# A change to a kernel

A Trainium2 kernel in raw Bass. Each change is traced through the code before it is run; then its result is given, and at the end why.

## The inputs

From the reference program:

~~~python
D_MODEL = 1024
BATCH = 1
SEQ = 256
DEPTH = 1
GLA_HEADS = 4
GLA_DK = 64
GLA_DV = 128
GLA_RANK = 16
GLA_TAU = 16.0
GLA_CHUNK = 64
MOBA_HEADS = 8
MOBA_HD = 64
MOBA_BLOCK = 256
MOBA_TOPK = 3
MOBA_QCHUNK = 64
ROPE_THETA = 10000.0
MIX_WIDTH = GLA_HEADS * GLA_DV + MOBA_HEADS * MOBA_HD
IN_SPLITS = (GLA_HEADS * GLA_DK, GLA_HEADS * GLA_DK, GLA_HEADS * GLA_DV, GLA_HEADS * GLA_DV,
             GLA_RANK, MOBA_HEADS * MOBA_HD, MOBA_HEADS * MOBA_HD, MOBA_HEADS * MOBA_HD)
IN_WIDTH = sum(IN_SPLITS)
PEER_HEADS = 8
PEER_NKEYS = 128
PEER_N = PEER_NKEYS * PEER_NKEYS
PEER_QDIM = 256
PEER_TOPK = 16
PEER_TOKCHUNK = 128
EPS = 1e-6
DEPTH_2 = 2
PLE_DIM = 256
BLOCK = 128
SB_HEADS = 8
SB_DIM = 64
SB_WIDTH = SB_HEADS * SB_DIM
HG_HEADS = 4
HG_DK = 128
HG_DV = 128
HG_QK = HG_HEADS * HG_DK
HG_V = HG_HEADS * HG_DV
HG_CHUNK = 64
AB_SPLITS = [SB_WIDTH] * 3 + [HG_QK] * 2 + [HG_V] * 2
AB_IN = sum(AB_SPLITS)
AB_OUT = SB_WIDTH + HG_V
SW_HEADS = 16
SW_KV_HEADS = 4
def setup_inputs(seed=0):
    out = dict(first_inputs(seed))
    for name, value in second_inputs(seed + 1).items():
        if name != "x":
            out[name + "_2"] = value
    return out
def setup_inputs(seed=0):
    import zlib
    import numpy as np
    out = dict(_drawn_inputs(seed))
    spreads = {}
    factors = {'gla_b_alpha': 2.838,
     'gla_out_norm_w': 4.944,
     'moba_q_norm_w': 8.0,
     'moba_k_norm_w': 8.0,
     'mix_scale': 5.554,
     'norm2_w': 25.589,
     'mix_norm_2': 3.925,
     'hg_out_norm_2': 7.07,
     'q_norm_2': 8.0,
     'k_norm_2': 8.0,
     'sinks_2': 64.0,
     'ffn_norm_2': 3.456,
     'ffn_conv_b_2': 3.612,
     'ple_norm_2': 64.0,
     'rel_bias_2': 4.992}
    for name, (base, spread) in spreads.items():
        noise = np.random.default_rng([zlib.crc32(name.encode()), seed]).standard_normal(out[name].shape)
        drawn = base * np.exp(spread * noise) if base else spread * noise
        out[name] = __import__('jax').numpy.asarray(drawn.astype(out[name].dtype))
    for name, factor in factors.items():
        out[name] = (out[name] * factor).astype(out[name].dtype)
    return out
~~~

## The kernel

This version passes the check below. Parts that the changes do not touch are left out, as marked.

~~~python
from contextlib import ExitStack
import numpy as np
import concourse.bass as bass
from concourse import mybir
F32 = mybir.dt.float32
F32R = mybir.dt.float32r
U32 = mybir.dt.uint32
ALU = mybir.AluOpType
ACT = mybir.ActivationFunctionType
AX = mybir.AxisListType.X
P = 128
D = 1024
S = 256
# ... lines 14 to 19 left out
PH, NKEYS, TOPK = 8, 128, 16
UNITS = TT * PH
# ... lines 22 to 25 left out
BANK = 512
PLAN = [("vecs", 1), ("norm0_0", 2), ("norm0_1", 2), ("win", 2), ("gr", 1), ("conv", 1), ("relb", 1),
# ... lines 28 to 32 left out
        ("norm2_1", 2), ("ab_0", 2), ("ab_1", 2), ("ab_2", 1), ("sb_T", 4), ("ab_2b", 1), ("sb_Z", 6), ("ab_3", 2),
# ... lines 34 to 47 left out
J, N = {}, {}
_at = 0
for _name, _n in PLAN:
    J[_name], N[_name] = _at, _n
    _at += _n
END = {k: J[k] + N[k] for k in J}
def tile_job(name, n, t):
    if name == "win":
        if n in (1, 5):
            return (J[f"win_{n}"], J[f"win_{n}b"])[t]
        return t + (J["win"] if n == 0 else J["win_2"] if n == 2 else J["win_3"] + 2 * (n - 3))
    if name in ("wout", "about", "cout"):
        return J[name + "_last"] if n == t == 1 else J[name] + 2 * t + n
    if name == "ab":
        return J[f"ab_{n}b"] if t and f"ab_{n}b" in J else J[f"ab_{n}"] + t
    if name.startswith("gate"):
        return (J[name + "_first"], J[name + "_mid"], J[name], J[name] + 1)[2 * t + n]
    if n == 2:
        return J["c_2b"] if t else J["c_2"]
    return J[name + "_first"] if n == t == 0 else J[name] + 2 * n + t - 1
# ... lines 68 to 71 left out
def shape_constants():
# ... lines 73 to 86 left out
    put("causal_add", np.concatenate([np.zeros((P, P)), np.where(t <= s, 0.0, NEG)], 1))
# ... lines 88 to 115 left out
def build(nc, a, out, at):
    ctx = ExitStack()
    with ctx:
        sems = {}
        def sem(name):
            if name not in sems:
                sems[name] = ctx.enter_context(nc.semaphore(name))
            return sems[name]
        def sb(name, shape, dt=F32):
            return ctx.enter_context(nc.sbuf_tensor(name, shape, dt))
# ... lines 126 to 130 left out
        def place(name, shape, col, dt=F32):
# ... lines 132 to 155 left out
        C = sb("consts", [P, sum(n for _, n in at.values())])
# ... lines 157 to 163 left out
        PS = ctx.enter_context(nc.psum_tensor("ps", [P, 8, BANK], F32))
        def const(name):
            o, n = at[name]
            return C[:, o:o + n]
        ident, cum, suf, incl, ones = (const(n) for n in ("ident", "cum", "suf", "incl", "ones"))
        causal_add = const("causal_add")
        zeros = causal_add[:, 0:P]
# ... lines 171 to 250 left out
        XP = PS[:, XP_BANK:XP_BANK + 2, :]
# ... lines 252 to 277 left out
        pe_done, evac_done = sem("pe_done"), sem("evac_done")
# ... lines 279 to 295 left out
        def halves(n):
            return (2 * n, 2 * n + 1)
# ... lines 298 to 312 left out
        PIECES += [x for n, c in enumerate(AB_ORDER) for x in chunk("ab", n, ((0, 1), (2, 3))[n % 2], ab_in, 512 * c)]
# ... lines 314 to 323 left out
        for name, n, h, src in PIECES:
# ... lines 325 to 342 left out
            else:
                w.used = (pe_done, tile_job(name, n // 2, 1) + 1)
# ... lines 345 to 348 left out
        def up_parts(j0, q):
            b, o = (j0 + 2 * q) % 8, UP_SUM[:, q, :].rearrange("p (g t) -> p g t", g=2)
            if b < 7:
                return [(o, PS[:, b:b + 2, :])]
            return [(o[:, g:g + 1, :], PS[:, (b + g) % 8:(b + g) % 8 + 1, :]) for g in range(2)]
# ... lines 354 to 359 left out
        def split_lo(eng, name, n):
            w = pieces[name, n]
            eng.wait_ge(raw_loaded[w.r], w.landed)
            eng.wait_ge(hi_ready[w.h], w.count)
            eng.tensor_tensor(w.lo[:, :], w.raw[:, :], w.hi[:, :].bitcast(F32), ALU.subtract).then_inc(lo_ready[w.h], 1)
# ... lines 365 to 371 left out
        def _(sp):
# ... lines 373 to 381 left out
            sp.dma_start(C[:, 0:P], a["c_small"][:, 0:P]).then_inc(sem("ident_loaded"), 16)
            for t in range(TT):
                sp.dma_start(X[:, t, :], a["x"][0, t * P:(t + 1) * P, :]).then_inc(sem(f"x_loaded{t}"), 16)
            for p in halves(0):
# ... lines 386 to 388 left out
            for p in halves(1):
                load("win", p)
            sp.dma_start(C[:, P:], a["c_small"][:, P:]).then_inc(sem("const_loaded"), 16)
# ... lines 392 to 407 left out
            for p in halves(0):
# ... lines 409 to 413 left out
            for p in halves(1):
# ... lines 415 to 426 left out
            sp.wait_ge(sem("rows_summed"), 4 * UNITS - 3)
            for p in halves(0):
                load("ab", p)
            sp.wait_ge(last_v_loaded[3], 16)
            for p in range(2, 14):
                load("ab", p)
            sp.wait_ge(sem("h_logf"), 1)
            sp.dma_start(SCR[:, 2048:2048 + 3 * P], a["c_levels"][:, 6 * P:9 * P]).then_inc(sem("spans_loaded"), 16)
            for p in halves(0):
# ... lines 436 to 438 left out
            for p in halves(1):
# ... lines 440 to 486 left out
        def _(pool):
            def split(name, n):
                w = pieces[name, n]
                pool.wait_ge(raw_loaded[w.r], w.landed)
                pool.wait_ge(hi_ready[w.h], w.count)
                for c0 in range(0, HALF, BANK):
                    c = slice(c0, c0 + BANK)
                    ins = pool.tensor_tensor(w.lo[:, c], w.raw[:, c], w.hi[:, c].bitcast(F32), ALU.subtract)
                ins.then_inc(lo_ready[w.h], 1)
# ... lines 496 to 505 left out
            for p in (*halves(1), *halves(3)):
# ... lines 507 to 512 left out
            for p in halves(0):
                split("wout", p)
            split("query", 1)
            pool.wait_ge(sem("n2w_loaded"), 16)
            pool.wait_ge(pe_done, END["norm1_0"])
            pool.tensor_tensor(XN[:, 0], XN[:, 0], N2W, ALU.mult).then_inc(sem("tokens_scaled"), 1)
            split("query", 2)
            def hold(s, value):
                pool.wait_ge(sem(s), value)
                if not isinstance(value, int):
                    pool.sem_inc(sem("gather_holds"))
            def gather(dst, table, q, n, loaded):
                nc.gpsimd.indirect_dma_start(
                    out=dst, out_offset=None, in_=table, in_offset=bass.IndirectOffsetOnAxis(ap=r_idx[:, q, n:n + 1], axis=0)
                ).then_inc(loaded, 16)
            def query_split(n):
                w = pieces["query", n]
                pool.wait_ge(hi_ready[w.h], w.count)
                pool.wait_ge(lo_ready[w.h], w.count)
            def first_pairs():
                pool.wait_ge(sem("idx_ready"), 1)
                for n in range(TOPK):
                    if n < 4:
                        query_split(n)
                    elif n == 4:
                        pool.wait_ge(*pieces["query", 0].used)
                    elif n in (6, 7, 8):
                        query_split((6, 7, 5)[n - 6])
                    elif n in (9, 11):
                        pool.wait_ge(*pieces["query", 6 if n == 9 else 7].used)
                    elif n == 13:
                        pool.wait_ge(pe_done, END["score_rest"])
                    gather(pair_buf[n], a["peer_uv"], 0, n, pair_loaded[n])
            def pairs(u, q, blocks=4):
                hold("idx_ready", u + 1)
                for b in range(blocks):
                    hold("rows_summed", u * 4 + (b - 3))
                    for n in range(4 * b, 4 * b + 4):
                        gather(pair_buf[n], a["peer_uv"], q, n, pair_loaded[n])
            first_pairs()
            pairs(1, 1)
            with pool.Fori(1, UNITS // 2 - 1) as i:
                pairs(i * 2, 0)
                pairs(i * 2 + 1, 1)
            pairs(UNITS - 2, 0)
            pairs(UNITS - 1, 1, 3)
            pool.wait_ge(sem("rows_summed"), 4 * UNITS - 4)
            for n in range(12, 16):
# ... lines 561 to 566 stand in the diff
                split("ab", p)
            pool.wait_ge(sem("h_sufexp"), 1)
            chunk_keys(hKST, hSF, 512, hKK)
            pool.wait_ge(sem("h_silu"), 2)
            gated_gain(HG_GAIN, proj_ab[:, :, 3072:3584])
            for l in range(2):
                for n in range(2, RING):
                    split(f"up{l}", n)
                def hidden(i, tiles):
                    for q in range(tiles):
                        pool.wait_ge(sem("silu_done"), i * RING + (FT * l + q + 1))
                        g, u = CT[:, q, 0:S], CT[:, q, S:2 * S]
                        hi = HHI[:, :, :].rearrange("p c t -> p (c t)")[:, bass.ds(i * (RING * S) + q * S, S)]
                        lo = HLO[:, :, :].rearrange("p c t -> p (c t)")[:, bass.ds(i * (RING * S) + q * S, S)]
                        pool.tensor_tensor(hi, g, u, ALU.mult).then_inc(sem("hidden_hi_ready"), 1)
                        pool.tensor_tensor(g, g, u, ALU.mult).then_inc(sem("hidden_full"), 1)
                        pool.wait_ge(sem("hidden_full"), i * RING + (FT * l + q + 1))
                        pool.wait_ge(sem("hidden_hi_ready"), i * RING + (FT * l + q + 1))
                        pool.tensor_tensor(lo, g, hi.bitcast(F32), ALU.subtract).then_inc(sem("hidden_ready"), 1)
                with pool.Fori(0, UP_BODIES) as i:
                    hidden(i, RING)
                hidden(UP_BODIES, FT % RING)
                for p in range(2):
                    split(f"gate{l}", p)
                split(f"gate{l}", 2)
                split(f"proj{l}", 0)
                if l == 0:
                    for p in range(0, 4, 2):
                        split("c", p)
                    pool.wait_ge(sem("att_max"), TT + 1)
                    split("cout", 0)
                    pool.wait_ge(evac_done, END["sw_O0"])
                    split("cout", 1)
                    pool.wait_ge(sem("att_max"), TT + 3)
                    split("cout", 2)
        @block.scalar
        def _(act):
            own = [0]
            def link(ins):
                own[0] += 1
                ins.then_inc(sem("act_chain"), 1)
                act.wait_ge(sem("act_chain"), own[0])
            root_no, rstd = [0], sem("root_done")
            def root(dst, src, n):
                root_no[0] += 1
                act.wait_ge(sem("sumsq_ready"), root_no[0])
                nc.scalar.activation(dst, src, ACT.Sqrt, bias=eps_col, scale=1.0 / n).then_inc(rstd, 1)
            def x_hi(j, col=None, pairs=PAIRS, jobs=(0, 1, 2, 3)):
                for n in jobs:
                    m = pairs[n]
                    act.wait_ge(pe_done, j + n + 1)
                    if col is None:
                        ins = act.copy(XHI[:, 2 * m:2 * m + 2, :], PS[:, (j + n) % 8, :].rearrange("p (c t) -> p c t", c=2))
                    for c in range(0 if col is None else 2):
                        f = 2 * m + c
                        ins = nc.scalar.activation(XHI[:, f, :], PS[:, (j + n) % 8, c * S:(c + 1) * S], ACT.Copy,
# ... lines 623 to 653 left out
            def norm_hi(k, t, parts=(0, 1)):
                for half in parts:
                    j = J[f"norm{k}_{t}"] + half
                    act.wait_ge(pe_done, j + 1)
                    for c in range(4):
                        f = 4 * half + c
                        col = NORM_COL[k] + f
                        ins = nc.scalar.activation(XHI[:, f, t * P:(t + 1) * P], PS[:, j % 8, c * P:(c + 1) * P], ACT.Copy,
                                                   scale=VEC[:, col:col + 1])
                    ins.then_inc(sem("norm_hi_ready"), 1)
            def split(name, n):
                split_hi(act, act.copy, name, n)
# ... lines 666 to 689 left out
            for p in halves(3):
                split("win", p)
            moba_root(0)
            for p in halves(4):
# ... lines 694 to 701 left out
            for p in halves(5):
                split("win", p)
            act.wait_ge(evac_done, tile_job("win", 4, 1) + 1)
# ... lines 705 to 718 left out
            def weights_out(j, t, u=None):
                for m in range(2 * (t + 1)):
# ... lines 721 to 723 left out
                    act.copy(dst, PS[:, (j + m) % 8, :].rearrange("p (b t) -> p b t", b=4)).then_inc(evac_done, 1)
            for p in halves(0):
# ... lines 726 to 730 left out
            def mixed(k, second):
# ... lines 732 to 735 left out
                if k:
                    root(SS[:, 16:24], SS[:, 8:16], GDV)
                    for p in halves(1):
                        split(second, p)
                x_hi(J[f"mix{k}"], MIX_COL[k], MIX_PAIRS[k], (2, 3))
                if not k:
                    for p in halves(1):
                        split(second, p)
            def residual_norm(k, name, between):
                sqrt_table()
                norm_root(k, 0, *(added(tile_job(name, n, 0)) for n in range(2)))
                norm_hi(k, 0)
                for piece in between:
                    split(*piece)
                norm_root(k, 1, *(added(tile_job(name, n, 1)) for n in range(2)))
                norm_hi(k, 1)
            mixed(0, "wout")
            residual_norm(1, "wout", [("query", 0), ("query", 1)])
            for n in range(2, 4):
                split("query", n)
            act.wait_ge(evac_done, J["subk_rest"])
            for m in range(3):
                j = J["subk_rest"] + m
                act.wait_ge(pe_done, j + 1)
                act.copy(SKT[:, 4 * m + 4:4 * m + 8, :], PS[:, j % 8, :].rearrange("p (b t) -> p b t", b=4)).then_inc(evac_done, 1)
            act.wait_ge(sem("head_done"), 2)
            act.copy(HEAD[:, 1], PS[:, J["query_0"] % 8, 0:2 * P]).then_inc(sem("head_copied"), 1)
            def query_cols(m):
                j = query_job(m)
                act.wait_ge(pe_done, j + 1)
                act.wait_ge(evac_done, j)
                if m == 0:
                    d, src = qT[:, 0:2, P:S], PS[:, j % 8, 2 * P:4 * P]
                else:
                    d, src = qT[:, 2 * m:2 * m + 2, :], PS[:, j % 8, :]
                act.copy(d, src.rearrange("p (c t) -> p c t", c=2)).then_inc(evac_done, 1)
            def gate_exp(u):
                act.wait_ge(sem("top_ready"), u + 1)
                nc.scalar.activation(r_e, r_e, ACT.Exp).then_inc(sem("gate_exp"), 1)
            def weights(u, q, b):
                act.wait_ge(sem("dots_done"), u * 4 + (b + 1))
                nc.scalar.activation(r_act[:, b % 2], r_dot[:, b % 2], ACT.Gelu).then_inc(sem("gelu_done"), 1)
                if b == 0:
                    act.wait_ge(sem("gates_ready"), u + 1)
                act.wait_ge(sem("gelu_done"), u * 4 + (b + 1))
                for k in range(4):
                    ins = nc.scalar.activation(r_wt[:, b % 2, k:k + 1], r_act[:, b % 2, k:k + 1], ACT.Copy,
                                               scale=r_gate[:, q, 4 * b + k:4 * b + k + 1])
                ins.then_inc(sem("weights_ready"), 1)
            def diag(u, b, wait=True):
                act.wait_ge(sem("weights_ready"), u * 4 + (b + 1))
                if wait:
                    act.wait_ge(sem("rows_summed"), u * 4 + (b - 3))
                for k in range(4):
                    ins = nc.scalar.activation(DIAG[b][:, k, :], ident, ACT.Copy, scale=r_wt[:, b % 2, k:k + 1])
                ins.then_inc(sem("diag_ready"), 1)
            def act_unit(u, q, last=False):
                if not last:
                    gate_exp(u + 1)
                for b in range(4):
# ... lines 796 to 801 stand in the diff
            for n in range(4, 8):
                split("query", n)
                query_cols(n - 2)
            weights(0, 0, 0)
            diag(0, 0, wait=False)
            query_cols(6)
            gate_exp(1)
            query_cols(7)
            for m in range(1, 8):
                j = score_job(m)
                act.wait_ge(pe_done, j + 1)
                act.wait_ge(evac_done, j)
                act.copy(SCORE[:, m * BANK:(m + 1) * BANK], PS[:, j % 8, :]).then_inc(evac_done, 1)
            for b in range(1, 4):
                weights(0, 0, b)
                diag(0, b, wait=False)
            act_unit(1, 1)
            with act.Fori(1, UNITS // 2 - 1) as i:
                act_unit(i * 2, 0)
                act_unit(i * 2 + 1, 1)
            norm_root(2, 0, added(J["peer_0"]), added(J["peer_0"] + 1))
# ... lines 823 to 831 stand in the diff
            norm_hi(2, 1)
            norm_root(2, 1, added(J["peer_1"]), added(J["peer_1"] + 1))
            for p in range(3, 10):
                split("ab", p)
            hq, hf, hg = proj_ab[:, :, 1536:2048], proj_ab[:, :, 2048:2560], proj_ab[:, :, 3072:3584]
            for n, (z, t) in enumerate(((ZL0, L0), (Z1, L1))):
                act.wait_ge(sem("sb_z"), 4 + 2 * n)
                nc.scalar.activation(t, z, ACT.Abs).then_inc(sem("sb_abs"), 1)
            for n, t in enumerate((L0, L1)):
                act.wait_ge(sem("sb_abs"), n + 1)
                nc.scalar.activation(t, t, ACT.Exp, scale=-1.0).then_inc(sem("sb_expabs"), 1)
            for n, t in enumerate((L0, L1)):
                act.wait_ge(sem("sb_expabs"), n + 1)
                nc.scalar.activation(t, t, ACT.Ln, bias=1.0).then_inc(sem("sb_log"), 1)
            for p in range(10, 12):
                split("ab", p)
            act.wait_ge(sem("h_abs"), 1)
            nc.scalar.activation(hKK, hf, ACT.Sigmoid, scale=-1.0).then_inc(sem("h_log"), 1)
            link(nc.scalar.activation(hLN, hLN, ACT.Exp, scale=-1.0))
            nc.scalar.activation(hLN, hLN, ACT.Ln, bias=1.0).then_inc(sem("h_log"), 1)
            for p in range(12, 14):
                split("ab", p)
            act.wait_ge(evac_done, END["ab_3"])
            nc.scalar.activation(hq, hq, ACT.Silu).then_inc(sem("h_silu"), 1)
            act.wait_ge(evac_done, END["sb_C"])
            nc.scalar.activation(Z0, Z0, ACT.Exp).then_inc(sem("sb_exp"), 1)
            nc.scalar.activation(Z1, Z1, ACT.Exp).then_inc(sem("sb_exp"), 1)
            act.wait_ge(evac_done, END["hg_B"])
            nc.scalar.activation(hT0, hBT, ACT.Exp).then_inc(sem("h_bexp"), 1)
            for n, L in enumerate(LEVELS[:3]):
                act.wait_ge(sem("h_rel"), n + 1)
                e = hE[n].rearrange("p (b i) -> p b i", i=2 * L)
                nc.scalar.activation(e[:, :, L:2 * L], e[:, :, L:2 * L], ACT.Exp).then_inc(sem("h_relexp"), 1)
                nc.scalar.activation(e[:, :, 0:L], e[:, :, 0:L], ACT.Exp, scale=-1.0).then_inc(sem("h_relexp"), 1)
            act.wait_ge(evac_done, END["hg_suf"])
            nc.scalar.activation(hSF, hSF, ACT.Exp).then_inc(sem("h_sufexp"), 1)
            for n in range(3, 6):
                for m in range(2):
                    j = J[f"hg_R{n}"] + m
                    act.wait_ge(pe_done, j + 1)
                    act.wait_ge(evac_done, j)
                    nc.scalar.activation(hE[n][:, m * BANK:(m + 1) * BANK], PS[:, j % 8, :], ACT.Exp).then_inc(evac_done, 1)
            act.wait_ge(evac_done, END["ab_6b"])
            nc.scalar.activation(hg, hg, ACT.Silu).then_inc(sem("h_silu"), 1)
            for p in halves(0):
                split("about", p)
            mixed(1, "about")
            def act_ffn(l, k, name):
                j0 = J[f"up{l}"]
                residual_norm(k, name, [(f"up{l}", 0), (f"up{l}", 1)])
                def up_copy(n):
                    p, t = n % 2, n // 2
                    act.wait_ge(sem("up_tokens_done"), 4 * l + n + 1)
                    act.copy(UP_TOKENS[:, (2 * p + t) * S:(2 * p + t + 1) * S],
                             PS[:, (j0 + 2 + 4 * t + p) % 8, 0:S]).then_inc(sem("up_copied"), 1)
# ... lines 887 to 892 left out
                def step(i, tiles, more):
# ... lines 894 to 896 left out
                    for q in range(tiles):
# ... lines 898 to 913 left out
                        for g in range(2):
                            ins = nc.scalar.activation(CT[:, q, g * S:(g + 1) * S], PS[:, (j0 + 2 * q + g) % 8, 0:S], ACT.Identity,
# ... lines 916 to 929 left out
            def gate_sigmoid(l, n, t):
                j = tile_job(f"gate{l}", n, t)
# ... lines 932 to 934 left out
                nc.scalar.activation(GATE[:, t, n * BANK:(n + 1) * BANK], PS[:, j % 8, :], ACT.Sigmoid,
# ... lines 936 to 971 left out
            def window_columns(j, n, dst):
                for m in range(n):
                    act.wait_ge(pe_done, j + m + 1)
                    act.wait_ge(evac_done, j + m)
                    act.copy(dst[:, 2 * m:2 * m + 2, :],
                             PS[:, (j + m) % 8, :].rearrange("p (c t) -> p c t", c=2)).then_inc(evac_done, 1)
            def window_key_pairs(j):
                for m in range(2):
                    act.wait_ge(pe_done, j + m + 1)
                    act.wait_ge(evac_done, j + m)
                    for par in range(2):
                        d = KZT[:, 4 * m:4 * m + 4, :].rearrange("p (c h) t -> p c h t", h=2)[:, :, par, :]
                        ins = nc.scalar.activation(d, PS[:, (j + m) % 8, :].rearrange("p (c t) -> p c t", c=2), ACT.Copy,
# ... lines 985 to 995 left out
            for p in halves(0):
# ... lines 997 to 1013 left out
        def _(v):
# ... lines 1015 to 1021 left out
            def bank(j):
                v.wait_ge(pe_done, j + 1)
                return PS[:, j % 8, :]
# ... lines 1025 to 1077 left out
            def norm_lo(k, t, parts=(0, 1)):
                v.wait_ge(evac_done, J[f"norm{k}_{t}"])
                for half in parts:
                    j = J[f"norm{k}_{t}"] + half
# ... lines 1082 to 1092 left out
            def evac_cols(name, n, dst, behind=None, order=None, between={}):
                for m in range(n):
                    for t in range(TT):
                        c = order[m] if order else m
                        j = tile_job(name, m, t)
# ... lines 1098 to 1100 left out
                    if m + 2 < n and (name, m + 2) not in (("win", 3), ("win", 5)):
                        for p in {"c": halves(m + 2)[1:], "ab": halves(m + 2)[:1], "win": halves(m + 2)}[name]:
                            split_lo(v, name, p)
# ... lines 1104 to 1110 left out
            def residual_norm(k, name, behind=None, last=None):
                for n in range(2):
                    residual(tile_job(name, n, 0), 0, n)
                norm_rstd(0)
                residual(tile_job(name, 0, 1), 1, 0)
                norm_lo(k, 0)
                if behind:
                    split_lo(v, *behind)
                residual(tile_job(name, 1, 1), 1, 1)
                norm_rstd(1)
                if last:
                    split_lo(v, *last)
# ... lines 1123 to 1127 left out
            for half in range(2):
                norm_lo(0, 0, (half,))
                split_lo(v, "win", half)
# ... lines 1131 to 1259 left out
            def last_splits():
                for p in halves(5):
                    split_lo(v, "win", p)
# ... lines 1263 to 1292 left out
            for p in halves(1):
                split_lo(v, "wout", p)
# ... lines 1295 to 1297 left out
            first = PS[:, J["score_first"] % 8, :]
# ... lines 1299 to 1392 left out
                    v.wait_ge(sem("gelu_done"), b - 1)
                for k in range(4):
                    dot(0, b, k, XN[:, 0].rearrange("p (m n) -> p m n", m=2))
            def vec_unit(u, q, finish=True, start=True):
                for b in range(4):
                    v.wait_ge(sem("gelu_done"), u * 4 + (b - 1))
                    for k in range(4):
                        n = 4 * b + k
                        dot(u, b, k)
                        if n < 7 and finish:
                            if n < 5:
                                route_stage(n + 9, u + 1, 1 - q)
                            if n >= 4:
                                route_stage(n + 10, u + 1, 1 - q)
                        if n >= 7 and start:
                            route_stage(n - 7, u + 2, q)
            route_stages(0, 0, range(17))
            split_lo(v, "query", 3)
            j = J["score"]
            v.wait_ge(evac_done, j)
            freed(nc.vector.tensor_copy(SCORE[:, 2 * P:BANK], bank(j)[:, 2 * P:]), j, wait=True)
            for n in range(4, 6):
                split_lo(v, "query", n)
            v.wait_ge(sem("tokens_scaled"), 1)
            first_dots(0)
            for n in range(6, 8):
                split_lo(v, "query", n)
            route_stages(1, 1, range(14))
            first_dots(1)
            route_stages(1, 1, range(14, 17))
            for b in range(2, 4):
                first_dots(b)
            v.wait_ge(evac_done, END["score_rest"])
            tokens_to_psum(0)
            route_stages(2, 0, range(9))
            vec_unit(1, 1)
            with v.Fori(1, PH // 2) as i:
                vec_unit(i * 2, 0)
                vec_unit(i * 2 + 1, 1)
            v.wait_ge(sem("dots_done"), 4 * PH)
            tokens_to_psum(1)
            with v.Fori(PH // 2, UNITS // 2 - 1) as i:
                vec_unit(i * 2, 0)
                vec_unit(i * 2 + 1, 1)
            for m in range(2):
                residual(J["peer_0"] + m, 0, m)
            norm_rstd(0)
# ... lines 1440 to 1447 stand in the diff
                step(nc.vector.scalar_tensor_tensor(out=X[:, 1, :], in0=pair_buf[12 + k][:, D:2 * D], scalar=r_wt[:, 1, k:k + 1],
                                                    in1=X[:, 1, :], op0=ALU.mult, op1=ALU.add), "rows_added")
            for m in range(2):
                residual(J["peer_1"] + m, 1, m)
            norm_lo(2, 1)
            norm_rstd(1)
            v.wait_ge(sem("norm_rstd"), rstd_no[0])
            hq, hf, hi, hg = (proj_ab[:, :, 1536 + 512 * n:2048 + 512 * n] for n in range(4))
            def h_abs():
                step(nc.vector.scalar_tensor_tensor(out=hLN, in0=hf, scalar=-1.0, in1=hf, op0=ALU.mult, op1=ALU.max), "h_abs")
            def h_log_f():
                v.wait_ge(sem("h_log"), 2)
                step(nc.vector.scalar_tensor_tensor(out=hf, in0=hf, scalar=0.0, in1=hLN, op0=ALU.min, op1=ALU.subtract), "h_logf")
            def level(n):
                L, e = LEVELS[n], hE[n]
                return (L, *(x.rearrange("p (b i) -> p b i", i=2 * L) for x in (hBT, e, hQT, hKT)))
            def relative(n):
                L, bt, e, _, _ = level(n)
                ref = bt[:, :, L - 1:L].broadcast_to([P, 4 * S // (2 * L), 2 * L])
                step(nc.vector.tensor_tensor(e, bt, ref, ALU.subtract), "h_rel")
            def operands(n):
                L, _, e, qv, kv = level(n)
                if n < 3:
                    v.wait_ge(sem("h_relexp"), 2 * n + 2)
                else:
                    v.wait_ge(evac_done, END[f"hg_R{n}"])
                step(nc.vector.tensor_tensor(e[:, :, L:2 * L], e[:, :, L:2 * L], qv[:, :, L:2 * L], ALU.mult), "h_lev", False)
                step(nc.vector.tensor_tensor(e[:, :, 0:L], e[:, :, 0:L], kv[:, :, 0:L], ALU.mult), "h_lev")
            v.wait_ge(sem("levels_loaded"), 16)
            def mask_level(n):
                v.wait_ge(evac_done, J[f"hg_L{n}"])
                for t in range(TT):
                    j = J[f"hg_L{n}"] + t
                    freed(nc.vector.copy_predicated(AT[:, t], bc(LEVEL_MASKS[:, n], 4, 1),
                                                    bank(j).rearrange("p (h n) -> p h n", h=4)), j, True)
            def sb_heads():
                transposed(J["sb_T"], 2, SQT)
                key_pairs(J["sb_T"] + 2, 2, KZT)
            def sb_logits():
                at_add = at["before_add"][0]
                for m in range(6):
                    j = J["sb_Z"] + m
                    heads, cols = (2, S) if m < 4 else (4, P)
                    add = bc(C[:, at_add:at_add + cols], heads, 1)
                    z, src = (x.rearrange("p (h t) -> p h t", h=heads) for x in (A[:, m * BANK:(m + 1) * BANK], bank(j)))
                    freed(nc.vector.scalar_tensor_tensor(out=z, in0=src, scalar=HD ** -0.5, in1=add, op0=ALU.mult, op1=ALU.add), j, True)
                    v.sem_inc(sem("sb_z"))
# ... lines 1495 to 1526 left out
            evac_cols("ab", 7, proj_ab, {2: h_gates, 5: h_log_f}, AB_ORDER,
# ... lines 1528 to 1553 left out
            split_lo(v, "about", 0)
            v.wait_ge(sem("gates_gained"), 2 * TT)
            head_norm(J["hg_O"], hg, XN[:, :, 512:1024], lambda: split_lo(v, "about", 1))
            x_lo(J["mix1"])
            for p in halves(1):
                split_lo(v, "about", p)
            def vec_ffn(l, k, name):
# ... lines 1561 to 1563 left out
                def conv(i, tiles, more):
                    for q in range(tiles):
# ... lines 1566 to 1575 left out
                        elif i or q:
                            split_lo(v, *more[RING * (i + 1) + q - 1])
# ... lines 1578 to 1580 left out
                        for tap in (1, 0):
# ... lines 1582 to 1584 left out
                            for g in range(2):
                                d = CT[:, q, g * S + n:(g + 1) * S]
                                ins = nc.vector.scalar_tensor_tensor(
                                    out=d, in0=PS[:, (j0 + 2 * q + g) % 8, 0:S - n],
# ... lines 1589 to 1597 left out
                split_lo(v, f"down{l}", RING - 1)
                for n in range(RING, FP):
                    split_lo(v, f"down{l}", n)
            def ple_add(l, t):
                for m in range(2):
                    j = J[f"proj{l}_{t}"] + m
# ... lines 1604 to 1607 left out
            def vec_ple(l, k):
# ... lines 1609 to 1619 left out
                split_lo(v, f"gate{l}", 3)
                norm_lo(k, 1)
                ple_add(l, 0)
                if l == 0:
                    norm_rstd(0)
                    split_lo(v, "c", 1)
# ... lines 1626 to 1646 left out
            def window_columns(m, t):
                j = tile_job("c", m, t)
# ... lines 1649 to 1656 left out
            split_lo(v, "c", 3)
# ... lines 1658 to 1660 left out
            for p in halves(2):
                split_lo(v, "c", p)
# ... lines 1663 to 1697 left out
            split_lo(v, "cout", 3)
# ... lines 1699 to 1702 left out
        def _(pe):
            def bank(j):
                if j >= 8:
                    pe.wait_ge(evac_done, j - 7)
                return PS[:, j % 8, :]
            def spin(j, n, cols=S):
                b = bank(j)
                for _ in range(n):
                    pe.matmul(b[:, 0:cols], ident, C[:, 0:cols], start=True, stop=True)
# ... lines 1712 to 1716 left out
            def mixed_T(k, attended, recurrences):
                if k:
                    pe.wait_ge(evac_done, attended)
                for n, m in enumerate(MIX_PAIRS[k]):
                    if n == (2 if k else 0) and recurrences:
                        if k:
                            spin(J[f"mix{k}"] + n, 9)
# ... lines 1724 to 1728 left out
            def norm_T(k, t):
                xn = X if k in LATE else XN
                for half in range(2):
                    if k == 0:
                        pe.wait_ge(sem(f"x_loaded{t}"), 16)
                    elif k == 5:
                        pe.wait_ge(sem("ple_added"), 2 * t + half + 1)
                    elif k in LATE:
                        pe.wait_ge(evac_done, J[{2: "peer", 4: "down0", 7: "down1"}[k] + f"_{t}"] + half + 1)
                    else:
                        xn_no[t] += 1
                        pe.wait_ge(xn_ready[t], xn_no[t])
                    transposes(J[f"norm{k}_{t}"] + half, [xn[:, t, (4 * half + c) * P:(4 * half + c + 1) * P] for c in range(4)])
            def product(o, x, w, first, last):
                pe.matmul(o, x[0], w[0], start=first, stop=False)
                pe.matmul(o, x[0], w[1], start=False, stop=False)
                return pe.matmul(o, x[1], w[0], start=False, stop=last)
# ... lines 1746 to 1754 left out
            def dense_tile(name, n, t, x_ready=(None, None), between=None, parts=(0, 1)):
                j = tile_job(name, n, t)
                b = bank(j) if 0 in parts else PS[:, j % 8, :]
                for half in parts:
                    if half and between:
                        between()
                    if x_ready[half] is not None:
                        pe.wait_ge(evac_done, x_ready[half])
                    hi, lo = split_weights(name, 2 * n + half, 4)
                    for c in range(4):
                        f = 4 * half + c
                        ins = product(b, xs(f, slice(t * P, (t + 1) * P)), (hi[:, c, :], lo[:, c, :]), f == 0, f == KC - 1)
                if 1 in parts:
                    ins.then_inc(pe_done, 1)
            def normed(k, t):
                return J[f"norm{k}_{t}"] + 1, J[f"norm{k}_{t}"] + 2
            def dense_chunk(name, n):
                for t in range(TT):
                    dense_tile(name, n, t)
            def residual_dense(name, k, ready, behind=None, between=None, behind_norm=None, idle=0):
                if between:
                    dense_tile(name, 0, 0, ready, parts=(0,))
                    between()
                    dense_tile(name, 1, 0, parts=(0,))
                    dense_tile(name, 0, 0, ready, parts=(1,))
                    dense_tile(name, 1, 0, parts=(1,))
                else:
                    dense_tile(name, 0, 0, ready)
                    dense_tile(name, 1, 0)
                dense_tile(name, 0, 1)
                norm_T(k, 0)
                dense_tile(name, 1, 1)
                if behind:
                    behind()
                spin(J[f"norm{k}_1"], idle)
                norm_T(k, 1)
# ... lines 1791 to 1794 left out
            pe.transpose(PS[:, J["vecs"], 0:72], VROW[0:72, :], ident[0:72, 0:72]).then_inc(pe_done, 1)
            for t in range(TT):
                norm_T(0, t)
            spin(J["win"], 8, P)
            for t in range(TT):
                dense_tile("win", 0, t, normed(0, t))
# ... lines 1801 to 1812 left out
            dense_tile("win", 1, 0)
# ... lines 1814 to 1818 left out
            dense_tile("win", 1, 1)
# ... lines 1820 to 1842 left out
            def outputs(j, count, values, queries):
                pe.wait_ge(sem("state_ready"), count + 1)
                for t in range(TT):
                    b = bank(j + t)
                    for h in range(4):
                        o = b[:, h * P:(h + 1) * P]
                        pe.matmul(o, AT[:, t, h, :], values(t, h), start=True, stop=False, skip_group_check=True)
                        for par in range(2):
                            c = 2 * t + par
                            if c:
                                ins = pe.matmul(o[par * CH:(par + 1) * CH, :], queries(t, h, par), ST[:, c - 1, h, :],
                                                start=False, stop=True, skip_group_check=True)
# ... lines 1855 to 1890 left out
            dense_tile("win", 5, 0)
# ... lines 1892 to 1895 left out
            dense_tile("win", 5, 1)
# ... lines 1897 to 1908 left out
            spin(J["mb_O0"], 5)
# ... lines 1910 to 1913 left out
            spin(J["mix0"], 3)
            mixed_T(0, END["mb_O1"], 1)
            spin(J["wout"], 3)
# ... lines 1917 to 1926 left out
            def head_columns(t, j):
                pe.wait_ge(sem("head_copied"), t + 1)
                for q in range(2):
                    ins = pe.transpose(PS[:, j % 8, (2 + q) * P:(3 + q) * P], HEAD[:, t, q * P:(q + 1) * P], ident)
# ... lines 1931 to 1937 left out
            b = PS[:, J["score_first"] % 8, :]
# ... lines 1939 to 1949 left out
                    for c in range(KC):
                        ins = product(b[:, q * S:(q + 1) * S], (hi[:, c, w0:w0 + P], lo[:, c, w0:w0 + P]), xs(c, slice(0, S)),
                                      c == 0, c == KC - 1)
                ins.then_inc(pe_done, 1)
            def scores(m):
                t, h0 = m // 4, (m % 4) * 2
                pe.wait_ge(evac_done, query_job(h0 + 1) + 1)
                b = bank(score_job(m))
                for n in range(0 if m else 2, 4):
                    u = 2 * h0 + n
                    ins = pe.matmul(b[:, n * P:(n + 1) * P], qT[:, u, t * P:(t + 1) * P], SKT[:, u, :], start=True, stop=True)
                ins.then_inc(pe_done, 1)
            queries(1)
            head_columns(1, J["query_0"]).then_inc(pe_done, 1)
            queries(2)
            scores(0)
            for m in range(3, 8):
                queries(m)
            for m in range(1, 8):
                scores(m)
            def sum_rows(u, t, last=False):
                for b in range(3 if last else 4):
                    if last and b == 2:
                        for _ in range(4):
                            for acc in accs:
                                pe.matmul(acc[:, 0:S], zeros, C[:, 0:S], start=False, stop=False, skip_group_check=True)
                    pe.wait_ge(sem("diag_ready"), u * 4 + (b + 1))
                    for k in range(4):
                        n = 4 * b + k
                        rows = pair_buf[n][:, D:2 * D]
                        for m in range(2):
                            ins = pe.matmul(PS[:, (J[f"peer_{t}"] + m) % 8, :], DIAG[b][:, k, :],
                                            rows[:, m * BANK:(m + 1) * BANK], start=False, stop=False, skip_group_check=True)
                    ins.then_inc(sem("rows_summed"), 1)
            for t in range(TT):
                accs = [bank(J[f"peer_{t}"] + m) for m in range(2)]
                for acc in accs:
                    pe.matmul(acc, zeros, C[:, 0:BANK], start=True, stop=False, skip_group_check=True)
                for u in range(0 if t else 2):
                    sum_rows(u, t)
                with pe.Fori(PH // 2 if t else 1, (t + 1) * PH // 2 - t) as i:
                    sum_rows(i * 2, t)
                    sum_rows(i * 2 + 1, t)
                if t:
                    norm_T(2, 0)
                    sum_rows(UNITS - 2, t)
# ... lines 1996 to 2002 stand in the diff
            pe.wait_ge(evac_done, END["ab_1"])
            qk_T(J["sb_T"], columns(proj_ab, 0, 8))
            dense_tile("ab", 2, 1)
            pe.wait_ge(evac_done, END["sb_T"])
            for m in range(4):
                b = bank(J["sb_Z"] + m)
                for n in range(2):
                    h = 2 * m + n
                    ins = pe.matmul(b[:, n * S:(n + 1) * S], KZT[:, h, 0:P], SQT[:, h // 2, :], start=True, stop=True)
                ins.then_inc(pe_done, 1)
            for m in range(2):
                b = bank(J["sb_Z"] + 4 + m)
                for n in range(4):
                    h = 4 * m + n
                    ins = pe.matmul(b[:, n * P:(n + 1) * P], KZT[:, h, P:S], SQT[:, h // 2, P:S], start=True, stop=True)
                ins.then_inc(pe_done, 1)
            for n in range(3, 5):
                dense_chunk("ab", n)
            dense_tile("ab", 5, 0)
            pe.wait_ge(sem("sb_plus"), 2)
            for m in range(4):
                b = bank(J["sb_C"] + m)
                pe.matmul(b, incl, SP_BANKS[m], start=True, stop=False, skip_group_check=True)
                pe.matmul(b.rearrange("p (h t) -> p h t", h=2)[:, :, P:S], ones, L1[:, 2 * m:2 * m + 2, :],
                          start=False, stop=True, skip_group_check=True).then_inc(pe_done, 1)
            for m in range(2):
                b = bank(J["sb_C"] + 4 + m)
                pe.matmul(b, incl, SP_BANKS[4 + m], start=True, stop=True).then_inc(pe_done, 1)
            dense_tile("ab", 5, 1)
            dense_tile("ab", 6, 0)
            pe.wait_ge(sem("h_logf"), 1)
            for m in range(2):
                b = bank(J["hg_B"] + m)
                for n in range(2):
                    for t in range(TT):
                        h = 2 * m + n
                        ins = pe.matmul(b[:, n * S + t * P:n * S + (t + 1) * P], proj_ab[:, t, 2048 + h * P:2048 + (h + 1) * P],
                                        cum, start=True, stop=True)
                ins.then_inc(pe_done, 1)
            pe.wait_ge(sem("h_silu"), 1)
            for m in range(2):
                transposes(J["hg_T"] + m, [proj_ab[:, t, 1536 + (2 * m + c) * P:1536 + (2 * m + c + 1) * P]
                                           for c in range(2) for t in range(TT)])
            for m in range(2):
                transposes(J["hg_T"] + 2 + m, [hKK[:, t, (2 * m + c) * P:(2 * m + c + 1) * P] for c in range(2) for t in range(TT)])
            dense_tile("ab", 6, 1)
# ... lines 2049 to 2088 left out
            spin(J["hg_L0"], 4)
# ... lines 2090 to 2096 left out
            spin(J["hg_L4"], 4)
# ... lines 2098 to 2102 left out
            spin(J["about"], 3)
            def up_tokens(l, p, t):
                hi, lo = split_weights(f"up{l}", p, KC)
                b = bank(J[f"up{l}"] + 2 + 4 * t + p)
                pe.wait_ge(evac_done, END[f"norm{(3, 6)[l]}_{t}"])
# ... lines 2108 to 2120 left out
            def ffn(l, k, ple):
                j0 = J[f"up{l}"]
                def up_tiles(i, tiles, first=0, inside=None):
                    for q in range(first, tiles):
# ... lines 2125 to 2127 left out
                        for g in range(2):
# ... lines 2129 to 2131 left out
                            b = PS[:, (j0 + 2 * q + g) % 8, :]
# ... lines 2133 to 2148 left out
                def down_tile(n, t):
# ... lines 2150 to 2152 left out
                    accs = [bank(J[f"down{l}_{t}"] + m) for m in range(2)]
# ... lines 2154 to 2170 left out
                norm_T(ple, 0)
                down_tile(FP - 1, 1)
            def ple(l, k):
                pe.wait_ge(sem("p_loaded"), 16 + 16 * l)
                transposes(J[f"pT{l}"], [PIN[:, l, t, c * P:(c + 1) * P] for c in range(2) for t in range(TT)])
                dense_tile(f"gate{l}", 0, 0, normed(k, 0))
                norm_T(k, 1)
                dense_tile(f"gate{l}", 1, 0)
                def proj(t):
# ... lines 2180 to 2182 left out
                    for m in range(2):
                        cols = slice(m * BANK, (m + 1) * BANK)
                        b = bank(J[f"proj{l}_{t}"] + m)
# ... lines 2186 to 2189 left out
                dense_tile(f"gate{l}", 0, 1, normed(k, 1))
                dense_tile(f"gate{l}", 1, 1)
                if l == 0:
                    norm_T(5, 0)
# ... lines 2194 to 2196 left out
            dense_tile("c", 0, 0, normed(5, 0), lambda: norm_T(5, 1))
            dense_tile("c", 0, 1, normed(5, 1))
# ... lines 2199 to 2202 left out
            dense_tile("c", 2, 0)
# ... lines 2204 to 2222 left out
            dense_tile("c", 2, 1, between=lambda: window_queries(0))
            window_logits(0)
            window_logits(1)
            spin(J["sw_P0"], 3)
            window_T(0)
            spin(J["sw_O0"], 2)
# ... lines 2229 to 2233 left out
            spin(J["sw_P2"], 3)
            window_T(2)
            window_out(1)
            spin(J["sw_P3"], 2)
# ... lines 2238 to 2267 left out
~~~

## The check

Each version is built for the chip and then run in the instruction-level simulator with its race detector on. The run must end, and the outputs must be finite and agree with the reference within bounds. A version can fail by a data race, a semaphore race, a deadlock, NaN or inf, wrong values, a read of memory that it has not written, or a refusal by the build. The simulator fills memory that was never written with NaN and refuses most reads of bytes that still belong to an earlier tile.

## Change 1, to the kernel above

~~~diff
--- before.py
+++ after.py
@@ -561,6 +561,8 @@
                 gather(pair_buf[n][:, 0:D], a["peer_u"][0], 1, n, pair_loaded[n])
             for n in range(12, 16):
                 gather(pair_buf[n][:, D:2 * D], a["peer_v"][0], 1, n, last_v_loaded[n - 12])
+            for p in halves(0):
+                split("ab", p)
             pool.wait_ge(sem("rows_summed"), 4 * UNITS - 1)
             pool.wait_ge(sem("rows_added"), 4)
             for p in (2, 3, 5, 7, 9, 11, 13):
@@ -796,6 +798,10 @@
                     weights(u, q, b)
                     if not (last and b == 3):
                         diag(u, b)
+                    if last and b == 2:
+                        act.wait_ge(sem("rows_summed"), 4 * UNITS - 2)
+                        for p in halves(0):
+                            split("ab", p)
             gate_exp(0)
             query_cols(1)
             query_cols(0)
@@ -823,9 +829,6 @@
             act_unit(UNITS - 2, 0)
             norm_hi(2, 0)
             act_unit(UNITS - 1, 1, last=True)
-            act.wait_ge(sem("rows_summed"), 4 * UNITS - 2)
-            for p in halves(0):
-                split("ab", p)
             sqrt_table()
             act.wait_ge(sem("rows_summed"), 4 * UNITS - 1)
             split("ab", 2)
@@ -1440,8 +1443,6 @@
             vec_unit(UNITS - 2, 0, start=False)
             norm_lo(2, 0)
             vec_unit(UNITS - 1, 1, finish=False, start=False)
-            for p in halves(0):
-                split_lo(v, "ab", p)
             v.wait_ge(sem("weights_ready"), 4 * UNITS)
             for k in range(4):
                 v.wait_ge(last_v_loaded[k], 16)
@@ -1996,7 +1997,11 @@
                     sum_rows(UNITS - 1, t, True)
                 for acc in accs:
                     pe.matmul(acc[:, 0:P], zeros, ident, start=False, stop=True, skip_group_check=True).then_inc(pe_done, 1)
-            dense_tile("ab", 0, 0, normed(2, 0), lambda: norm_T(2, 1))
+            spin(J["norm2_1"], 8)
+            dense_tile("ab", 0, 0, normed(2, 0), parts=(0,))
+            spin(J["norm2_1"], 8)
+            norm_T(2, 1)
+            dense_tile("ab", 0, 0, normed(2, 0), parts=(1,))
             dense_tile("ab", 0, 1, normed(2, 1))
             dense_chunk("ab", 1)
             dense_tile("ab", 2, 0)
~~~

### Trace

1. The hunks, in order.
 - Pool: after the last `peer_v` gathers, `split("ab", p)` for p = 0, 1. It touches `w.raw`, `w.hi`, `w.lo`, `raw_loaded`, `hi_ready` and `lo_ready`.
 - Scalar, `act_unit`: with `last and b == 2`, a wait on `rows_summed` of 4*UNITS-2, then `split("ab", 0..1)`.
 - Scalar, after the units: that same wait and those splits are removed.
 - Vector: `split_lo(v, "ab", p)` for p = 0, 1 is removed.
 - PE: `dense_tile("ab", 0, 0, ...)` is cut into part 0 and part 1 around `norm_T(2, 1)`, and two `spin(J["norm2_1"], 8)` are added. These write the PSUM bank of job `norm2_1`.

2. Scalar split: can it block itself? UNITS is TT*PH = 16, so the last unit is u = 15. At b = 2 ACT has already issued `diag(15, 2)`, and `diag_ready` reaches 63. The new wait asks for `rows_summed` of 62, which PE posts after block b = 1 of unit 15. That block needs `diag_ready` of 62, already posted. The raw data comes from SP, which loads after `rows_summed` of 4*UNITS-3 = 61. No part of this depends on a later ACT instruction, so there is no cycle. `weights(15, 3, 3)` only comes later.

3. Pool split: who produces its inputs, and is the order legal? `split` waits on `raw_loaded[w.r]` and `hi_ready[w.h]`, then posts `lo_ready[w.h]` once, as `split_lo` did. One increment moves from VectorE to Pool, so the count per piece is unchanged. All operands are SBUF pieces, so GpSimd's lack of PSUM access does not matter. The Pool wait before it is `rows_summed` of 60, and the gathers of 12..15 are issued first. `hi_ready` comes from ACT after 62, which needs no Pool instruction placed after the split. There is no deadlock here. Which bytes `w.lo` names is left out; the hi wait does imply that blocks 0 and 1 of unit 15 have been summed.

4. PE order inside the cut tile. Before, `dense_tile` with `between` ran half 0, then `norm_T(2, 1)`, then half 1. The new lines run the same sequence. For part 1, `b` is `PS[:, j % 8, :]`, the same bank, and `start` is `f == 0`, true only in part 0. `pe_done` is incremented under `if 1 in parts`, after the two norm jobs, so the numbering ("norm2_1" then "ab_0") holds. A spin posts nothing to `pe_done`. The cut alone changes nothing.

5. Does a spin's `start=True` harm the open accumulation of `ab_0`? By the Trainium skill's PSUM page, a first matmul clears only the bits of its own 2 KiB bank. `norm2_1` and `ab_0` are two jobs apart, hence in different banks. That question closes.

6. Which bank does the spin write, and what lives there? The PE code gives the job sequence: at t = 0 the two `pe_done` increments of `peer_0`; at t = 1 `norm_T(2, 0)`, two jobs, since its readers wait for `J["norm2_0"] + 1` and `+ 2`; then the two closings of `peer_1`; then `norm2_1`. With p = `J["peer_0"]`:
 - `peer_0` = p, p+1
 - `norm2_0` = p+2, p+3
 - `peer_1` = p+4, p+5
 - `norm2_1` = p+6, p+7
 These eight jobs cover all eight banks once each.

7. Where is `XP = PS[:, XP_BANK:XP_BANK + 2, :]`? `XP_BANK` itself is left out, but its value can be bounded. `tokens_to_psum(0)` runs while `peer_0` accumulates, so XP is not p, p+1. `tokens_to_psum(1)` is called after `dots_done` of 4*PH, and its contents serve units 8 to 15. In that time `peer_1` is accumulating in p+4, p+5, and `norm_T(2, 0)` transposes into p+2, p+3 before `sum_rows(UNITS - 2, t)`. Only banks p+6, p+7 are left. XP therefore occupies exactly the banks of `norm2_1`, and the spin writes its first bank, columns 0:256.

8. Does anything still read XP when the spin starts? The reader is `dot(u, b, k)` in `vec_unit(15, 1)`. The body of `dot` is left out; the calls in `first_dots` pass `XN[:, 0]` explicitly, before the tokens are put into PSUM, while those in `vec_unit` pass nothing, which fits the PSUM copy being the default. The last reads are the four dots of b = 3 in unit 15.

9. What has PE waited for before the first spin? In `sum_rows(15, 1, True)` the loop is `range(3 if last else 4)`, so b = 0, 1, 2. Its last wait is `diag_ready` of 15*4 + 3 = 63. That follows `weights_ready` of 63, then `gelu_done` of 63, then `dots_done` of 63: the dots of b = 2 are finished. The dots of b = 3 raise `dots_done` to 64, and PE waits on nothing that follows from it. Block 3's rows are added on VectorE, after `weights_ready` of 64. The closing `zeros, ident` matmuls have no wait.

10. Does `bank()` inside `spin` supply the order? It does `pe.wait_ge(evac_done, j - 7)` with j = p+6, so `evac_done` >= p-1. That covers the job eight places earlier, part of the query/score work, evacuated long before. It knows nothing of XP, which is written by `tokens_to_psum` and is not a job at that point. The wait is met at once.

11. How was the bank protected before? `norm_T(2, 1)` waits for `evac_done` of `J["peer_1"] + half + 1`, posted by `residual(J["peer_1"] + m, 1, m)`, which sits on VectorE after all the dots. Part 0 also used to wait on `lo_ready` from `split_lo(v, "ab", p)`, placed after `vec_unit(UNITS - 1, ...)`. The first spin precedes both kinds of wait. The second spin follows part 0, whose lo now comes from Pool and whose hi comes from ACT before `weights(15, 3, 3)`, so it too carries no order after the b = 3 dots. `normed(2, 0)` concerns `norm2_0` only.

12. Timing. After `dots_done` of 63, VectorE goes straight to the dots of b = 3. PE meanwhile needs gelu, weights, diag and eight matmuls. Four long dots, or a late gather for 12..15, keep XP in use during this window. The matmuls then write the bank that VectorE is reading. The PSUM page of the Trainium skill names TensorE write against VectorE read on one bank and quadrant as a collision which the hardware does not arbitrate. A dot starting after the write would also take overwritten token values.

13. Weighing. The split moves and the cut tile hold on the printed lines. The spins on `J["norm2_1"]` write token banks that VectorE's last four dots still read, with no semaphore between them. That is a data race on PSUM, met before any value comparison; wrong values would be its consequence. The remaining doubt is the unprinted `dot` body and `XP_BANK`, which step 7 bounds. The forecast is a data race on the XP bank.

Verdict before the run: it fails with a data race (chance of passing: 9 in 100).

### Result

The version failed with a data race.

~~~text
PsumBankConflict: PSUM bank conflict (core 0): PE WRITE(ps) and the earlier DVE READ(ps) both use PSUM bank 2, partitions 0-31, and nothing orders them: the earlier instruction is DVE instruction #1150 and engine PE is only synchronized with DVE instructions through #1145.
Prior Instruction I-4377 : DVE TENSOR_TENSOR_REDUCE wait:S[pair_loaded14]>=256 out=[dt.float32@work_a_65_set+2048:[[4096, 128], [1, 1024]], dt.float32@proj_59_set+7018:[[7168, 128], [1, 1]]] in=[dt.float32@work_a_65_set+2048:[[4096, 128], [1, 1024]], dt.float32@ps_set+1024:[[4096, 128], [1, 1024]], 0, 1] isa_opcode=174 verify=True op_name=TENSOR_TENSOR_REDUCE rd1_en=True subdim=0 shape=CustomDveShape.TTSS imm2=0.0 row=1 perf_max=0 stateful=False 
Current Instruction I-7369 :  PE Matmult wait:S[evac_done]>=83 out=[dt.float32@ps_set+1024:[[4096, 128], [1, 256]]] in=[dt.float32@consts_set:[[1302, 128], [1, 256]], dt.float32@consts_set:[[1302, 128], [1, 128]]] start_tensor_calc=True stop_tensor_calc=True tile_size=(128, 128) tile_position=(0, 0) 
~~~

## Trying a fix

Steps 7 to 10 found this. The PE line's `evac_done` >= 83 makes `J["norm2_1"]` 90, bank 2; the DVE read waits on `pair_loaded14`, so it is a block 3 dot. Both spins need a dead bank: job `J["ab_0"] + 1` is 93, bank 5, already evacuated.

~~~diff
--- before.py
+++ after.py
@@ -1998,7 +1998,7 @@
                 for acc in accs:
                     pe.matmul(acc[:, 0:P], zeros, ident, start=False, stop=True, skip_group_check=True).then_inc(pe_done, 1)
-            spin(J["norm2_1"], 8)
+            spin(J["ab_0"] + 1, 8)
             dense_tile("ab", 0, 0, normed(2, 0), parts=(0,))
-            spin(J["norm2_1"], 8)
+            spin(J["ab_0"] + 1, 8)
             norm_T(2, 1)
             dense_tile("ab", 0, 0, normed(2, 0), parts=(1,))
~~~

Bank 5 last held `peer_0`'s second half; `norm_T(2, 0)` already waited for its evacuation at 86. The next real use is the `ab_0` tile for t = 1, which starts afresh, while part 0's open sum sits in bank 4. No count changes. The remaining risk is a hidden second fault: the earlier `ab` splits on ACT and Pool write `w.hi` and `w.lo`, whose placement is left out, before the block 3 dots end. Chance of passing: 83 in 100.

The patched version passed the check.

The run bears out the forecast: with both spins in bank 5, no conflict and no second fault appears in the simulator; the version was not run on a chip. The patch cures the fault and adds no wait. It keeps the moved splits, the cut tile and both spins. The second spin's move was not tested alone. The placement of `w.hi` and `w.lo`, which the forecast left open as a left-out line, raised no error.

## Why change 1 failed

The rule is that a matmul's write and another engine's access to the same PSUM bank and quadrant must be ordered, and that a write which replaces data must come after the last read that needs them, data parked there outside the job numbering included. The ban on overlap comes from the PSUM page of the Trainium skill. In this kernel `bank(j)` orders the write only after the numbered evacuations up to the job eight places earlier.

Before the change, PE's first write to this bank after the tokens were put there came from `norm_T(2, 1)`, behind the `peer_1` residuals, which VectorE issues after all dots.

A chip can be harmed: the same page says a TensorE write overlapping a VectorE read in one bank and quadrant is not arbitrated and raises an error (not run).

The trace in hindsight. The trace's forecast was right, and steps 7 to 9 decided it. The message confirms `XP_BANK` = 2, p = 84, and, in step 10, p-1 = 83. Steps 2 and 11 are false in one detail: "`weights(15, 3, 3)`" should be `weights(15, 1, 3)`, since `act_unit(UNITS - 1, 1, last=True)` passes q = 1; the ordering argument stands. Step 8 rested on the left-out `dot` body, which the printed DVE operands settle. Step 10's "part of the query/score work" holds: the PE code runs `scores(m)` for m = 1 to 7 just before `peer_0`, so job 82, eight places before 90, is one of them. The second spin, also blamed in step 11, has the same operands and wait, so the message alone does not tell the two apart; the first is the one that PE reaches first, and the patched version has neither on that bank.

To carry over. When filler matmuls are added on a PSUM bank, list every other engine's earlier reads and writes of that bank, including those of data parked there outside the job numbering, and find the order that puts each before the filler.
